# A change to a kernel

A Trainium2 kernel in raw Bass. Each change is traced through the code before it is run; then its result is given, and at the end why.

## The inputs

From the reference program:

~~~python
D_MODEL = 1024
BATCH = 1
SEQ = 256
DEPTH = 1
GDN_HEADS = 8
GDN_DK = 128
GDN_DV = 128
GDN_CONV = 4
GDN_CHUNK = 64
MLA_HEADS = 8
MLA_Q_RANK = 384
MLA_KV_RANK = 256
MLA_NOPE = 128
MLA_ROPE = 64
MLA_V = 128
ROPE_THETA = 10000.0
Q_BLOCK = 128
D_FF = 2816
FFN_CONV = 3
EPS = 1e-6
SPLIT_SIZES = (
    3 * GDN_HEADS * GDN_DK if GDN_DK == GDN_DV else 2 * GDN_HEADS * GDN_DK + GDN_HEADS * GDN_DV,
    GDN_HEADS * GDN_DV,
    GDN_HEADS,
    GDN_HEADS,
    MLA_Q_RANK,
    MLA_KV_RANK,
    MLA_ROPE,
    D_MODEL,
    D_MODEL,
)
D_IN = sum(SPLIT_SIZES)
DEPTH_2 = 2
GRID_W = 64
CTX_LEN = 256
N_MIXERS = 2
N_A = (DEPTH_2 + 1) // 2
N_B = DEPTH_2 // 2
D_MIX = D_MODEL
CHUNK = 128
CM_GROUPS = 8
CM_GROUP_DIM = D_MIX // CM_GROUPS
SSM_GROUP = 16
SSM_GROUPS = D_MIX // SSM_GROUP
SSM_STATE = 64
PEER_HEADS = 8
PEER_KEYS = 128
PEER_EXPERTS = PEER_KEYS * PEER_KEYS
PEER_TOPK = 16
PEER_DKEY = 512
PEER_DHALF = PEER_DKEY // 2
PEER_BLOCK = 128
N_MOD = 6
def setup_inputs(seed=0):
    out = dict(first_inputs(seed))
    for name, value in second_inputs(seed + 1).items():
        if name != "x":
            out[name + "_2"] = value
    return out
def setup_inputs(seed=0):
    import zlib
    import numpy as np
    out = dict(_drawn_inputs(seed))
    spreads = {}
    factors = {'gdn_norm_g': 3.792,
     'mla_q_norm_g': 8.0,
     'mla_kv_norm_g': 7.974,
     'ctx_2': 64.0,
     'c_ctx_2': 64.0,
     'ada_b_2': 2.897,
     'norm1_g_2': 8.0,
     'norm2_g_2': 8.0,
     'final_g_2': 7.37,
     'cm_ln_g_2': 8.0,
     'cm_ln_b_2': 8.0,
     'cm_b_s_2': 8.0,
     'ssm_lam_re_2': 64.0,
     'ssm_lam_im_2': 27.096,
     'ssm_log_step_2': 37.6,
     'ssm_b_re_2': 40.2,
     'ssm_b_im_2': 43.168,
     'ssm_c_re_2': 41.184,
     'ssm_c_im_2': 39.248,
     'peer_w_q_2': 3.431,
     'peer_keys_2': 3.439,
     'peer_u_2': 3.793,
     'peer_v_2': 3.412}
    for name, (base, spread) in spreads.items():
        noise = np.random.default_rng([zlib.crc32(name.encode()), seed]).standard_normal(out[name].shape)
        drawn = base * np.exp(spread * noise) if base else spread * noise
        out[name] = __import__('jax').numpy.asarray(drawn.astype(out[name].dtype))
    for name, factor in factors.items():
        out[name] = (out[name] * factor).astype(out[name].dtype)
    return out
~~~

## The kernel

This version passes the check below. Parts that the changes do not touch are left out, as marked.

~~~python
from contextlib import ExitStack
import numpy as np
import concourse.bass as bass
from concourse import mybir
F32 = mybir.dt.float32
U32 = mybir.dt.uint32
F32R = mybir.dt.float32r
ALU = mybir.AluOpType
ACT = mybir.ActivationFunctionType
AX = mybir.AxisListType.X
P = 128
D = 1024
KD_ = D // P
S = 256
# ... lines 15 to 18 left out
RING = 4
SLOT = 1024
NEXP = 128
TOPK = 16
NG = 64
NCH = 32
LEVELS = 7
PI_, PM_, PO_, PB_, PC_, NPAR = 0, 16, 46, 62, 94, 142
# ... lines 27 to 38 left out
NCOLS = _n
# ... lines 40 to 51 left out
class Line:
    def __init__(self, eng, sem_of, chain):
        self.eng, self.sem_of, self.chain = eng, sem_of, chain
        self.base, self.k = 0, 0
        self.given, self.taken = {}, {}
        self.lin = 0
        self.slots = 0
    def do(self, ins):
        self.k += 1
        ins.then_inc(self.chain, 1)
        self.eng.wait_ge(self.chain, self.base + self.k)
    def give(self, ins, name):
        n = self.given[name] = self.given.get(name, 0) + 1
        ins.then_inc(self.sem_of(name), 1)
        self.eng.wait_ge(self.sem_of(name), n)
    def mark(self, ins, name):
        self.given[name] = self.given.get(name, 0) + 1
        ins.then_inc(self.sem_of(name), 1)
    def take(self, name):
        n = self.taken[name] = self.taken.get(name, 0) + 1
        self.eng.wait_ge(self.sem_of(name), n)
    def loop(self, count, per):
        start, b0 = self.k, self.base
        assert b0 == 0
        with self.eng.Fori(0, count) as i:
            self.base = start + i * per
            self.k = 0
            yield i
            assert self.k == per, (self.k, per)
        self.base, self.k = 0, start + count * per
def build(nc, io):
    ctx = ExitStack()
    with ctx:
        sems = {}
        def sem(name):
            if name not in sems:
                sems[name] = ctx.enter_context(nc.semaphore(name))
            return sems[name]
        sb = lambda name, shape, dt=F32: ctx.enter_context(nc.sbuf_tensor(name, shape, dt))
        T0 = NCOLS + 4864 + 64
        ring = sb("ring", [P, RING, SLOT])
        with nc.sbuf_tensor("rows_split", [P, 2, 2, SLOT], F32R) as t:
            SPL = t[:, :, :, :]
        X = sb("X", [P, KD_, 2 * S])[:, :, :]
        with nc.sbuf_tensor("input_split", [P, 2, KD_, S], F32R) as t:
            HR = t[:, :, :, :]
        H = sb("H", [P, KD_, 2 * S])[:, :, :]
        arena = sb("arena", [P, 32768])
        CFR = sb("coef_split", [P, 2, 2, S], F32R)[:, :, :, :]
        small = sb("small", [P, T0 + 576])
        psum = ctx.enter_context(nc.psum_tensor("psum", [P, 4096], F32))
        def view(t, off, *shape, parts=P):
            n = int(np.prod(shape))
            a = t[0:parts, off:off + n]
            if len(shape) == 2:
                return a.rearrange("p (a b) -> p a b", a=shape[0])
            if len(shape) == 3:
                return a.rearrange("p (a b c) -> p a b c", a=shape[0], b=shape[1])
            if len(shape) == 4:
                return a.rearrange("p (a b c d) -> p a b c d", a=shape[0], b=shape[1], c=shape[2])
            return a
        A = lambda off, *shape, parts=P: view(arena, off, *shape, parts=parts)
        PS = lambda off, *shape, parts=P: view(psum, off, *shape, parts=parts)
        bank = lambda b: psum[:, 512 * b:512 * b + 512]
# ... lines 116 to 121 left out
        ident, ones, iota = col("ident", 0, P), col("ones", 0, P), col("iota", 0, P)
        E0 = NCOLS
        assert NCOLS + NCOLS1 <= E0 + 2816
        MOD = view(small, T0, 2, 48, 2)
        SA = view(small, T0 + 192, 2, 2, 8, 2)
        CS = view(small, T0 + 256, 8, 2)
        R1 = view(small, E0 + 2816, 512)
        R2 = view(small, E0 + 3328, 512)
        NGC = view(small, T0 + 272, 2, 8)
        TSUM = view(small, T0 + 288, 16)
        TMAX = view(small, T0 + 304, 16)
# ... lines 133 to 155 left out
        AT = A(29696, 16, P)
        ROWS = A(31744, 4, S, parts=8)
# ... lines 158 to 170 left out
        SC = A(20480, 8, 384)
# ... lines 172 to 178 left out
        SQX2 = A(0, 8, 2 * S)
# ... lines 180 to 184 left out
        QT = A(0, 32, S)
        HT = A(28672, 8, S)
# ... lines 187 to 193 left out
        TS = A(18432, 16, 16)
# ... lines 195 to 199 left out
        G = A(0, NEXP, S)
        K3 = view(small, E0, 3, S)
        EA = view(small, E0 + 768, 2, 8, P)
        EB = view(small, E0 + 2816, 2, 8, P)
# ... lines 204 to 209 stand in the diff
        PW = A(14336, 9, 2, NG)
        TP = A(16384, 24, NG)
        LAM = A(16384 + 24 * NG, 3, NG)
        TB1, TB2 = A(18432, NG, 16), A(19456, NG, 16)
        G0 = E0 + 1792
        PARS = view(small, G0, NPAR)
        WCI = view(small, G0 + 142, 2, P)
        WCM = view(small, G0 + 398, 2, P)
        WW = view(small, G0 + 654, 2, 240)
        WT1 = view(small, G0 + 1134, 240)
        WT2 = view(small, G0 + 1374, 240)
# ... lines 221 to 231 left out
        ST1 = view(small, E0 + 128, 2, NG)
        ST2 = view(small, E0 + 256, 2, NG)
        YT = A(20480, 8, S)
        SG = A(22528, 8, S)
# ... lines 236 to 241 stand in the diff
            a = nseg(names[0])[0]
# ... lines 243 to 261 stand in the diff
            pool.dma_start(RAW, io["ssm_b"]).then_inc(sem("ssm_loaded"), 16)
            pool.dma_start(RAWC, io["ssm_c"]).then_inc(sem("ssm_loaded"), 16)
            pool.dma_start(LAM, io["ssm_lam"]).then_inc(sem("ssm_loaded"), 16)
# ... lines 265 to 271 stand in the diff
            pool.wait_ge(sem("lags_stored"), 32 * NG)
            def batch(src, q):
                pool.dma_start(MB[:, q % 2].rearrange("p g r n -> p g (r n)"), src[8 * (q % 8):8 * (q % 8) + 8].rearrange("g p n -> p g n"))\
# ... lines 275 to 277 left out
            for t in range(8):
                for q in range(4):
                    pool.dma_start(TOEP[:, 16 * q:16 * q + 16, t, :],
                                   io["lags"][16 * q:16 * q + 16, 16 * (7 - t):16 * (7 - t) + P, :]
                                   .rearrange("g p c -> p g c")).then_inc(sem("toep_loaded"), 16)
# ... lines 283 to 289 stand in the diff
                sp.dma_start(dst, src).then_inc(sem(name), 16)
            load(X[:, :, 0:S], io["x"])
            load(small[:, 0:NCOLS], io["cols"])
            load(small[:, NCOLS:NCOLS + NCOLS1], io["cols1"])
            load(X[:, :, S:2 * S], io["ctx"])
            n = 0
            nb = 0
            fast = 0
            behind = 0
            def fill(src, m):
                sp.dma_start(ring[:, m % RING, :], src).then_inc(sem(f"slot_loaded{m % RING}"), 16)
            def one(src):
                nonlocal n, nb, behind
                if behind:
                    sp.wait_ge(sem("u_low"), NEXP * fast)
                    sp.wait_ge(sem("v_low"), NEXP * fast)
                    behind -= 1
                elif n >= RING:
# ... lines 308 to 316 stand in the diff
                    with sp.Fori(0, count // RING) as i:
                        for b in range(RING):
                            sp.wait_ge(sem("slot_begun"), i * RING + (nb + b - RING + 2))
                            fill(io["w"][i * RING + (a + b)], n + b)
                    n, nb = n + count, nb + count
                    continue
                u, v = io["u"][a], io["v"][a]
# ... lines 324 to 339 stand in the diff
                    sp.wait_ge(sem("u_low"), n0 + j)
                    fill(u[j + 1], n)
                    if j == 2:
                        sp.wait_ge(sem("v_low"), n0 + 1)
                    fill(v[j], n + 1)
                    n += 2
                with sp.Fori(1, (NEXP - 2) // 2) as i:
                    for b in range(2):
                        sp.wait_ge(sem("u_low"), i * 2 + (n0 + b + 1))
                        fill(u[i * 2 + (b + 2)], n + 2 * b)
                        sp.wait_ge(sem("v_low"), i * 2 + (n0 + b))
# ... lines 351 to 353 left out
                sp.wait_ge(sem("v_low"), NEXP * fast - 2)
# ... lines 355 to 361 left out
        def _(pe):
            L = Line(pe, sem, sem("pe_chain"))
            mm = pe.matmul
            def arrived(w):
                pe.wait_ge(sem(f"slot_loaded{w % RING}"), 16 * (w // RING + 1))
            def evacuated():
                pe.wait_ge(sem("lin_free"), L.lin)
            def linear(tiles, kt, rhs, n, m=P):
                w0, l0 = L.slots, L.lin
# ... lines 371 to 383 left out
                            last.then_inc(sem("slot_begun"), 1)
# ... lines 385 to 513 left out
                            last.then_inc(sem("slot_begun"), 1)
# ... lines 515 to 519 left out
            for h in range(NH):
                for c, (a, n) in enumerate(((0, P), (P, S))):
                    q = slice(P * c, P * c + P)
                    mm(bank(h)[:, a:a + n], QN[:, h, q], KN[:, h, 0:n], start=(c == 0), stop=False,
                       skip_group_check=True)
                    last = mm(bank(h)[:, a:a + n], QP[:, h // 2, q], KPP[:, h % 2, 0:n], start=False, stop=True,
                              skip_group_check=True)
# ... lines 527 to 550 left out
            w0 = L.slots
            def ada(q, i=None):
                for k in range(8):
# ... lines 554 to 558 left out
                    for f in range(2):
                        last = mm(bank(2 * (q % 2) + f)[0:2, :], CS[:, k, :],
                                  ring[:, w % RING, 512 * f:512 * f + 512], start=(k == 0), stop=(k == 7))
                        if f == 0:
                            last.then_inc(sem("slot_begun"), 1)
# ... lines 564 to 569 left out
                    ada(b, i)
            L.slots += 96
            pe.wait_ge(sem("ada_evacuated"), 12)
# ... lines 573 to 585 stand in the diff
                                      start=(k == 0 and (w, x) == (0, 0)), stop=(k == 7 and w == 1))
# ... lines 587 to 612 stand in the diff
                    arrived(L.slots)
                    for q in range(4):
                        for i in range(2):
                            for d in range(2):
# ... lines 617 to 620 left out
                                if q == 0 and i == 0 and d == 0:
                                    last.then_inc(sem("slot_begun"), 1)
# ... lines 623 to 627 left out
                for m in range(3):
                    for i in range(2):
                        last = pe.transpose(PS(S * m + P * i, P), KK[:, m, P * i:P * i + P], ident)
# ... lines 631 to 637 stand in the diff
                        last = mm(PS(1024 * b + P * t, P), EB[:, b, t, :], EA[:, b, t, :], start=(t % 4 == 0),
                                  stop=True, skip_group_check=True)
                    last.then_inc(sem("gates_built"), 1)
                for b in range(2):
                    build(32 * p + b, b, True)
                with pe.Fori(1, 16) as i:
# ... lines 644 to 710 stand in the diff
            linear(16, 8, H, 512)
            evacuated()
            rowsum(Z[:, 8:16, :], 8, 512, None)
# ... lines 714 to 722 left out
            for h in range(8):
                for n in range(4):
# ... lines 725 to 728 left out
                        last.then_inc(sem("slot_begun"), 1)
                    last = mm(o, ones[0:1, :], BS[:, P * h:P * h + P], start=False, stop=True,
                              skip_group_check=True)
# ... lines 732 to 756 left out
            for q in range(8):
# ... lines 758 to 760 left out
                for g in range(8):
                    for r in range(2):
                        last = mm(PS(1024 * (q % 4) + P * g + 64 * r, 64), MB[:, q % 2, g, r, :],
                                  UG[:, 8 * q + g, :], start=(g % 4 == 0 and r == 0), stop=True,
                                  skip_group_check=True)
# ... lines 766 to 770 left out
            for q in range(8):
# ... lines 772 to 774 left out
                for g in range(8):
# ... lines 776 to 779 left out
                    for r in range(2):
                        last = mm(o, HS[:, :, r, gg], MB[:, q % 2, g, r, :], start=False, stop=(r == 1),
                                  skip_group_check=True)
# ... lines 783 to 797 left out
        def _(act):
# ... lines 799 to 801 left out
            def evacuate(tiles, fn):
                l0 = L.lin
                turns = L.loop(tiles // 2, 0) if tiles >= 8 else [0]
                for i in turns:
                    for b in range(2):
                        act.wait_ge(sem("lin_ready"), i * 2 + (l0 + b + 1))
                        fn(i * 2 + b, bank(b)).then_inc(sem("lin_free"), 1)
                act.wait_ge(sem("lin_free"), l0 + tiles)
                L.lin += tiles
            def others(tiles):
                L.lin += tiles
            def norm(src, dst, ready):
                if ready:
                    L.take(ready)
                L.give(f(dst, src, ACT.Square), "squares")
                root(R1[:, 0:src.shape[2]], R2[:, 0:src.shape[2]])
# ... lines 818 to 873 left out
            norm(X[:, :, 0:S], SQX, None)
            others(FT)
            act.wait_ge(sem("lin_free"), L.lin)
            L.give(f(UF[:, 0:FK, :], UF[:, 0:FK, :], ACT.Silu), "ffn_gate")
# ... lines 878 to 884 stand in the diff
                        act.wait_ge(sem("up_ready"), j + n0)
                    copy(SPL[:, 0, 0, :], ring[:, w % RING, :]).then_inc(sem("u_high"), 1)
                def high_v(j, w, i=None, first=False):
                    arrived(w, i)
                    if not first:
                        act.wait_ge(sem("coef_used"), j + n0)
                    copy(SPL[:, 1, 0, :], ring[:, w % RING, :]).then_inc(sem("v_high"), 1)
                def arrived(w, i):
                    v = 16 * (w // RING + 1)
                    act.wait_ge(sem(f"slot_loaded{w % RING}"), v if i is None else i * 16 + v)
                def gelu(j, b, first=False):
                    act.wait_ge(sem("up_ready"), j + (n0 + 1))
# ... lines 897 to 946 stand in the diff
                        act.wait_ge(sem("inj_stored"), g * 16)
                    copy(STGI, bank(6)[:, 0:S].rearrange("p (r m) -> p r m", r=2)).then_inc(sem("inj_evacuated"), 1)
                    act.wait_ge(sem("inj_evacuated"), g + 1)
                    act.dma_start(io["inj"][g], STGI.rearrange("p r m -> p (r m)")).then_inc(sem("inj_stored"), 16)
                    act.wait_ge(sem("cm_ready"), g + 1)
                    act.dma_start(io["cm"][g], WCM.rearrange("p r m -> p (r m)")).then_inc(sem("cm_stored"), 16)
                def lags(g, first=False):
                    act.wait_ge(sem("lags_turned"), g + 1)
                    if not first:
                        act.wait_ge(sem("lags_stored"), g * 32)
                    copy(STGK, bank(7)[:, 0:32].rearrange("p (m c) -> p m c", m=2)).then_inc(sem("lags_evacuated"), 1)
# ... lines 958 to 978 stand in the diff
            L.take("ssm_angle")
            L.do(f(TP[:, 6, :], TP[:, 1, :], ACT.Exp))
            L.do(f(TP[:, 7, :], TP[:, 4, :], ACT.Sin))
            L.give(f(TP[:, 8, :], TP[:, 5, :], ACT.Sin), "ssm_trig")
            with act.Fori(0, 6) as i:
                for b in range(2):
                    act.wait_ge(sem("ada_ready"), i * 2 + (b + 1))
                    copy(MR[:, i * 2 + b, :], PS(1024 * b, D, parts=2)).then_inc(sem("ada_evacuated"), 1)
# ... lines 987 to 1019 left out
            peer(2, 0)
            norm(X[:, :, 0:S], SQX, None)
        @block.vector
# ... lines 1023 to 1033 stand in the diff
                for i in turns:
                    for b in range(2):
                        dve.wait_ge(sem("lin_ready"), i * 2 + (l0 + b + 1))
                        fn(i * 2 + b, bank(b), b).then_inc(sem("lin_free"), 1)
                dve.wait_ge(sem("lin_free"), l0 + tiles)
                L.lin += tiles
# ... lines 1040 to 1046 left out
            def norm(src, g, dst, kt, inv, n=S):
                inv_var(inv, bank(7)[:, 0:n], R1[:, 0:n])
                for k in range(kt):
                    last = stt(dst[:, k, :], src[:, k, :], g[:, k:k + 1], R2[:, 0:n], ALU.mult, ALU.mult)
                return last
            def scalar_of(name, t, k=0, per=1):
                return small[:, bass.ds(t * per + (COLS[name][0] + k), 1)]
            def conv(taps, name, dst):
                def fn(t, ps, b):
                    w = lambda j: scalar_of(name, t, j, taps)
                    L.do(ts(dst[:, t, :], ps[:, 0:S], w(taps - 1), None, ALU.mult))
                    for j in range(1, taps):
                        ins = stt(dst[:, t, j:S], ps[:, 0:S - j], w(taps - 1 - j), dst[:, t, j:S],
# ... lines 1060 to 1076 left out
            for c in range(2):
                t = slice(P * c, P * c + P)
                ins = ts(ROWS[:, 3, t], ROWS[:, 1, t], -1.0, ROWS[:, 1, P * c + P - 1:P * c + P],
# ... lines 1080 to 1091 left out
            for h in range(NH):
                for c in range(2):
                    d = DEC[:, h, P * c:P * c + P]
                    ins = ts(d, d, NGC[:, c, h:h + 1], 0.0, ALU.add, ALU.min)
# ... lines 1096 to 1250 left out
            for l in range(2):
                for w in range(2):
                    g = over(col("norm2" if w else "norm1", 8 * l, 8), 2, 2)
                    ins = stt(SA[:, l, w], MOD[:, l, 24 * w + 8:24 * w + 16, :], 1.0, g, ALU.add, ALU.mult)
            L.give(ins, "mods_used")
            def modulated(l, w, halves):
# ... lines 1257 to 1259 left out
                for c in range(halves):
                    for k in range(8):
                        h = H[:, k, S * c:S * c + S]
                        ins = ts(h, h, SA[:, l, w, k, c:c + 1], MOD[:, l, 24 * w + k, c:c + 1], ALU.mult, ALU.add)
                L.give(ins, "normed")
            def top16(rows):
# ... lines 1266 to 1268 left out
                         lambda v, x, s, w: dve.max(v[:, 8:16], w),
                         lambda v, x, s, w: dve.max_index(x[:, 8:16], v[:, 8:16], w))
                for step in steps:
# ... lines 1272 to 1281 stand in the diff
                    dve.wait_ge(sem("gelu_done"), j + (n0 + 1))
                    L.do(tt(CT[:, b, :], AC[:, b, :], G[:, j, :], ALU.mult))
                    if not first:
                        dve.wait_ge(sem("coef_used"), j + (n0 - 1))
                    L.do(cp(CFR[:, b, 0, :], CT[:, b, :]))
                    tt(CFR[:, b, 1, :], CT[:, b, :], CFR[:, b, 0, :].bitcast(F32), ALU.subtract)\
                        .then_inc(sem("coef_ready"), 1)
                low(0, 0, w0)
                low(0, 1, w0 + 1)
                coef(0, 0, True)
                low(1, 0, w0 + 2)
                w1 = w0 + 3
                low(0, 2, w1)
                coef(1, 1, True)
                low(1, 1, w1 + 1)
                low(0, 3, w1 + 2)
                coef(2, 0)
                low(1, 2, w1 + 3)
                for i in L.loop((NEXP - 2) // 2 - 1, 4):
                    for b in range(2):
                        low(0, i * 2 + (b + 4), w1 + 2 * b)
                        coef(i * 2 + (b + 3), 1 - b)
                        low(1, i * 2 + (b + 3), w1 + 2 * b + 1)
                coef(NEXP - 1, 1)
# ... lines 1306 to 1320 stand in the diff
                    others(8)
                    L.take("key_scores")
                    top16([(SV[:, i, 4 * s + q, :], IDX[:, i, 4 * s + q, :],
                            bank(2 + 2 * (s % 2) + i)[:, P * q:P * q + P], WK[:, 4 * i + q, :])
                           for i in range(2) for q in range(4)])
                    hs = slice(2 * s, 2 * s + 2)
                    for i in range(2):
                        ins = tt(cand[:, i, hs], over(sv[:, i, hs, 0, :], 16, 3), over(sv[:, i, hs, 1, :], 16, 2),
# ... lines 1329 to 1352 left out
                def onehots(n, b, t0, first):
                    if not first:
                        dve.wait_ge(sem("gates_built"), n - 1)
# ... lines 1356 to 1415 stand in the diff
                dve.wait_ge(sem("coef_used"), NEXP * p + NEXP)
                for d in range(8):
                    x = X[:, d, off:off + S]
                    ins = stt(x, PS(1024 + S * d, S), MOD[:, l, 40 + d, c:c + 1], x, ALU.mult, ALU.add)
# ... lines 1420 to 1428 left out
            for k in range(8):
                ins = ts(zv[:, k, :], zv[:, k, :], col("ln_g", k), col("ln_b", k), ALU.mult, ALU.add)
# ... lines 1431 to 1435 left out
            def add_gated(t, ps, b):
                for c in range(2):
                    x = X[:, t, S * c:S * c + S]
                    g = small[:, bass.ds(t * 2 + (T0 + 2 * 16 + c), 1)]
                    ins = stt(x, ps[:, S * c:S * c + S], g, x, ALU.mult, ALU.add)
                return ins
            evacuate(8, add_gated, 0)
            dve.wait_ge(sem("par_stored"), 16)
# ... lines 1444 to 1467 left out
            for d in range(8):
                ins = stt(YT[:, d, :].rearrange("p (n s) -> p n s", s=8),
# ... lines 1470 to 1480 left out
FIRST_ROW = (SEGS["q0"][0] + 36, SEGS["q0"][0] + 72 + 2 * NEXP, SEGS["q0"][0] + 132 + 4 * NEXP)
# ... lines 1482 to 1534 left out
        "up": slots(tiles(a["w_up"][0])), "down": slots(tiles(a["w_down"][0])),
# ... lines 1536 to 1546 left out
    stream = np.concatenate([seg[n] for n in SEGS])
# ... lines 1548 to 1555 left out
        "iota": np.tile(np.arange(P, dtype=f), (P, 1)), "norm_mix": by_feature(a["norm_mix_g"][0]),
# ... lines 1557 to 1587 left out
    io = {n: nc.dram_tensor(f"in_{n}", x.shape, mybir.dt.from_np(x.dtype), kind="ExternalInput").ap()
          for n, x in arrays.items()}
    io["out"] = nc.dram_tensor("out_x", (P, KD_, S), F32, kind="ExternalOutput").ap()
    for n, shape in (("parked", (P, KD_ * 2 * S)), ("par", (P, NG * NPAR)), ("inj", (NG, P, S)), ("cm", (NG, P, S)), ("lags", (NG, 240, 16))):
        io[n] = nc.dram_tensor(f"scratch_{n}", shape, F32, kind="Internal").ap()
# ... lines 1593 to 1595 left out
~~~

## The check

Each version is built for the chip and then run in the instruction-level simulator with its race detector on. The run must end, and the outputs must be finite and agree with the reference within bounds. A version can fail by a data race, a semaphore race, a deadlock, NaN or inf, wrong values, a read of memory that it has not written, or a refusal by the build. The simulator fills memory that was never written with NaN and refuses most reads of bytes that still belong to an earlier tile. The race detector takes semaphore waits and drains, with what follows from them, as order. Queue order serves between TensorE's matmuls and transposes, except in the row-tile case below; on another engine it does not order a compute instruction's write after an earlier compute instruction's read, whatever the distance. It also counts as data races, when nothing orders them, two engines on one PSUM bank and 32-partition quadrant, reads included; two matmuls from different row tiles of one tiling mode into one bank and quadrant; and two Pool instructions in which different Q7 cores both read or both write the same 16 partitions, the cores being counted from each operand's start partition. A wait on an engine's compute instruction covers its earlier compute instructions. Most reads of SBUF or PSUM bytes last written under another tensor's name are refused, padding included.

## Change 1, to the kernel above

~~~diff
--- before.py
+++ after.py
@@ -204,6 +204,7 @@
         AC = view(small, E0 + 768, 2, S)
         CF = view(small, E0 + 1280, 2, S)
         KS = view(small, E0 + 4864, 2, 3, 8)
+        KS2 = view(small, E0 + 4912, 2, 8)
         PAR = A(20480, NG, NPAR)
         RAW = A(29568, 2, NG, 16)
         RAWC = A(12288, 2, NG, 16)
@@ -236,6 +237,11 @@
         TMPX = A(24576, 2, S)
         CT = CF
         out_t = A(0, 8, S)
+        def over(a, n, at):
+            a = a.unsqueeze(at)
+            shape = list(a.shape)
+            shape[at] = n
+            return a.to_broadcast(shape)
         nseg = lambda name: SEGS[name]
         stream = []
         def seg(*names):
@@ -243,19 +249,35 @@
             b = nseg(names[-1])[0] + nseg(names[-1])[1]
             stream.append(("w", a, b - a))
         seg("in", "q0")
-        stream.append(("uv", 0, True))
+        stream.append(("uv", 0, 0))
         seg("q0", "q0")
-        stream.append(("uv", 0, False))
+        stream.append(("uv", 0, 0))
         seg("ssm_in", "q1")
-        stream.append(("uv", 1, True))
+        stream.append(("uv", 1, 0))
         block = ctx.enter_context(nc.Block())
         @block.gpsimd
         def _(pool):
-            def park(n):
-                pool.wait_ge(sem("input_parts"), n + 1)
+            L = Line(pool, sem, sem("pool_chain"))
+            def peer(p, beside=None):
+                pool.wait_ge(sem("input_parts"), p + 1)
                 pool.dma_start(io["parked"], X.rearrange("p d t -> p (d t)")).then_inc(sem("x_parked"), 16)
-                pool.wait_ge(sem("x_parked"), 16 * n + 16)
-                pool.wait_ge(sem("coef_used"), (NEXP, 3 * NEXP)[n])
+                pool.wait_ge(sem("chosen_evacuated"), p + 1)
+                def onehots(n, b, t0, first):
+                    if not first:
+                        pool.wait_ge(sem("gates_built"), n - 1)
+                    L.do(pool.tensor_copy(KS2[:, b], K3[:, 1, bass.ds(t0, 8)]))
+                    for t in range(8):
+                        last = pool.tensor_scalar(EB[:, b, t, :], iota, KS2[:, b, t:t + 1], None, ALU.is_equal)
+                    last.then_inc(sem("key_rows_ready"), 1)
+                for b in range(2):
+                    onehots(32 * p + b, b, 8 * b, True)
+                for i in L.loop(15, 2):
+                    for b in range(2):
+                        onehots(i * 2 + (32 * p + 2 + b), b, i * 16 + (16 + 8 * b), False)
+                if beside:
+                    beside()
+                pool.wait_ge(sem("x_parked"), 16 * p + 16)
+                pool.wait_ge(sem("coef_used"), NEXP * (p + 1))
                 pool.dma_start(X.rearrange("p d t -> p (d t)"), io["parked"]).then_inc(sem("x_back"), 16)
             pool.dma_start(H[:, :, S:2 * S], io["pos"]).then_inc(sem("pos_loaded"), 16)
             pool.wait_ge(sem("x_normed"), 1)
@@ -265,7 +287,46 @@
             pool.dma_start(BS, io["bs"]).then_inc(sem("bs_loaded"), 16)
             pool.wait_ge(sem("par_ready"), 1)
             pool.dma_start(io["par"], PAR.rearrange("p g n -> p (g n)")).then_inc(sem("par_stored"), 16)
-            park(0)
+            pool.wait_ge(sem("par_stored"), 16)
+            peer(0)
+            RE, IM = ((0, 0), (1, 1), ALU.subtract), ((0, 1), (1, 0), ALU.add)
+            def outer(out, pw, mat, n, how):
+                a = [over(PARS[:, pw + n * r:pw + n * r + n], 16, 2) for r in range(2)]
+                m = [over(PARS[:, mat + 16 * r:mat + 16 * r + 16], n, 1) for r in range(3 if mat == PC_ else 2)]
+                t1 = WT1[:, 0:16 * n].rearrange("p (n c) -> p n c", c=16)
+                t2 = WT2[:, 0:16 * n].rearrange("p (n c) -> p n c", c=16)
+                (p1, m1), (p2, m2), op = how
+                pool.tensor_tensor(t1, a[p1], m[m1], ALU.mult)
+                L.do(pool.tensor_tensor(t2, a[p2], m[m2], ALU.mult))
+                return pool.tensor_tensor(out.rearrange("p (n c) -> p n c", c=16), t1, t2, op)
+            def injection(g, first=False):
+                if not first:
+                    pool.wait_ge(sem("lags_turned"), g)
+                pool.dma_start(PARS, io["par"][:, bass.ds(g * NPAR, NPAR)]).then_inc(sem("par_loaded"), 16)
+                pool.wait_ge(sem("par_loaded"), g * 16 + 16)
+                if not first:
+                    pool.wait_ge(sem("inj_turned"), g)
+                    pool.wait_ge(sem("cm_stored"), g * 16)
+                L.do(outer(WCI[:, 0, :], PI_, PB_, 8, RE))
+                outer(WCI[:, 1, :], PI_, PB_, 8, IM).then_inc(sem("inj_ready"), 1)
+                pool.wait_ge(sem("inj_ready"), g + 1)
+                L.do(outer(WCM[:, 0, :], PO_, PC_, 8, RE))
+                outer(WCM[:, 1, :], PO_, PC_, 8, ((0, 2), (1, 0), ALU.subtract)).then_inc(sem("cm_ready"), 1)
+                pool.wait_ge(sem("cm_ready"), g + 1)
+            def lags(g, first=False):
+                if not first:
+                    pool.wait_ge(sem("lags_turned"), g)
+                L.do(outer(WW[:, 0, :], PM_, PB_, 15, RE))
+                outer(WW[:, 1, :], PM_, PB_, 15, IM).then_inc(sem("lags_ready"), 1)
+                pool.wait_ge(sem("lags_ready"), g + 1)
+            def matrices():
+                pool.wait_ge(sem("gates_evacuated"), 64)
+                injection(0, True)
+                lags(0, True)
+                for i in L.loop(NG - 1, 9):
+                    injection(i + 1)
+                    lags(i + 1)
+            peer(1, matrices)
             pool.wait_ge(sem("acc_evacuated"), 2)
             pool.wait_ge(sem("inj_stored"), 16 * NG)
             pool.wait_ge(sem("cm_stored"), 16 * NG)
@@ -283,7 +344,7 @@
             for q in range(2, 16):
                 pool.wait_ge(sem("injected" if q < 10 else "y_ready"), q - 1 if q < 10 else q - 9)
                 batch(io["inj"] if q < 8 else io["cm"], q)
-            park(1)
+            peer(2)
         @block.sync
         def _(sp):
             def load(dst, src, name="inputs_loaded"):
@@ -308,9 +369,8 @@
                     sp.wait_ge(sem("slot_begun"), nb - RING + 2)
                 fill(src, n)
                 n, nb = n + 1, nb + 1
-            for kind, a, split in stream:
+            for kind, a, count in stream:
                 if kind == "w":
-                    count = split
                     while count % RING or n < RING or behind:
                         one(io["w"][a])
                         a, count = a + 1, count - 1
@@ -324,16 +384,6 @@
                 one(u[0])
                 one(u[1])
                 one(v[0])
-                if not split:
-                    with sp.Fori(0, (NEXP - 2) // 2) as i:
-                        for b in range(2):
-                            sp.wait_ge(sem("slot_begun"), i * 4 + (nb + 2 * b - RING + 2))
-                            fill(u[i * 2 + (b + 2)], n + 2 * b)
-                            sp.wait_ge(sem("slot_begun"), i * 4 + (nb + 2 * b - RING + 3))
-                            fill(v[i * 2 + (b + 1)], n + 2 * b + 1)
-                    n, nb = n + 2 * (NEXP - 2), nb + 2 * (NEXP - 2)
-                    one(v[NEXP - 1])
-                    continue
                 nb -= 3
                 n0 = NEXP * fast
                 for j in (1, 2):
@@ -573,13 +623,13 @@
             for t in range(96):
                 last = pe.transpose(PS(2048 + 2 * t, 2), MR[:, t // 8, P * (t % 8):P * (t % 8) + P], ident[0:2, 0:2])
             L.mark(last, "mods_ready")
-            def split_experts(n0, s0):
+            def split_experts(n0, matrices):
                 parts = ((0, 0), (0, 1), (1, 0))
                 L.take("input_parts")
                 def up(j, b, first=False):
                     if not first:
                         pe.wait_ge(sem("gelu_done"), j + (n0 - 1))
-                    pe.wait_ge(sem("u_low"), j + (s0 + 1))
+                    pe.wait_ge(sem("u_low"), j + (n0 + 1))
                     for k in range(8):
                         for w, x in parts:
                             last = mm(bank(b)[:, 0:S], SPL[:, 0, w, P * k:P * k + P], HR[:, x, k, :],
@@ -587,26 +637,48 @@
                     last.then_inc(sem("up_ready"), 1)
                 def down(j, b, first=False):
                     pe.wait_ge(sem("coef_ready"), j + (n0 + 1))
-                    pe.wait_ge(sem("v_low"), j + (s0 + 1))
+                    pe.wait_ge(sem("v_low"), j + (n0 + 1))
                     for d in range(8):
                         for w, x in parts:
                             last = mm(PS(1024 + S * d, S), SPL[:, 1, w, P * d:P * d + P], CFR[:, b, x, :],
                                       start=(first and d % 2 == 0 and (w, x) == (0, 0)), stop=False,
                                       skip_group_check=True)
                     last.then_inc(sem("coef_used"), 1)
+                def injection(g, first=False):
+                    pe.wait_ge(sem("inj_ready"), g + 1)
+                    if not first:
+                        pe.wait_ge(sem("inj_evacuated"), g)
+                    for r in range(2):
+                        last = pe.transpose(bank(6)[:, P * r:P * r + P], WCI[:, r, :], ident)
+                    last.then_inc(sem("inj_turned"), 1)
+                def lags(g, first=False):
+                    pe.wait_ge(sem("lags_ready"), g + 1)
+                    if not first:
+                        pe.wait_ge(sem("lags_evacuated"), g)
+                    for m in range(2):
+                        for r in range(2):
+                            last = mm(bank(7)[:, 16 * m:16 * m + 16], WW[:, r, 112 * m:112 * m + P],
+                                      PARS[:, PC_ + 32 * r:PC_ + 32 * r + 16], start=(m == 0 and r == 0),
+                                      stop=(r == 1), skip_group_check=True)
+                    last.then_inc(sem("lags_turned"), 1)
                 up(0, 0, True)
                 up(1, 1, True)
                 down(0, 0, True)
+                if matrices:
+                    injection(0, True)
+                    lags(0, True)
                 with pe.Fori(0, (NEXP - 2) // 2) as i:
                     for b in range(2):
                         up(i * 2 + (b + 2), b)
                         down(i * 2 + (b + 1), 1 - b)
+                        if matrices:
+                            (lags if b else injection)(i + 1)
                 down(NEXP - 1, 1)
             def peer(p, off):
                 rowsum(SQX2, 8, S)
                 L.take("normed")
                 for s in range(4):
-                    linear(8, 8, HT if p != 1 else H, S)
+                    linear(8, 8, HT, S)
                     evacuated()
                     if s >= 2:
                         L.take("key_scores_used")
@@ -631,7 +703,8 @@
                 L.mark(last, "chosen_turned")
                 L.take("chosen_evacuated")
                 def build(n, b, first):
-                    pe.wait_ge(sem("onehots_ready"), n + 1)
+                    pe.wait_ge(sem("gate_rows_ready"), n + 1)
+                    pe.wait_ge(sem("key_rows_ready"), n + 1)
                     if not first:
                         pe.wait_ge(sem("gates_evacuated"), n - 1)
                     for t in range(8):
@@ -644,67 +717,8 @@
                     for b in range(2):
                         build(i * 2 + (32 * p + b), b, False)
                 pe.wait_ge(sem("gates_evacuated"), 32 * p + 32)
-                w0, n0 = L.slots, NEXP * p
-                if p != 1:
-                    split_experts(n0, NEXP * (p // 2))
-                    L.slots += 2 * NEXP
-                    L.take("acc_evacuated")
-                    return
-                def up(j, b, r, wait, first=False):
-                    wait()
-                    if not first:
-                        pe.wait_ge(sem("gelu_done"), j + (n0 - 1))
-                    for k in range(8):
-                        last = mm(bank(b)[:, 0:S], ring[:, r % RING, P * k:P * k + P], H[:, k, 0:S],
-                                  start=(k == 0), stop=(k == 7))
-                        if k == 0:
-                            last.then_inc(sem("slot_begun"), 1)
-                    last.then_inc(sem("up_ready"), 1)
-                def down(j, b, r, wait, first=False):
-                    wait()
-                    pe.wait_ge(sem("coef_ready"), j + (n0 + 1))
-                    for d in range(8):
-                        last = mm(PS(1024 + S * d, S), ring[:, r % RING, P * d:P * d + P], CF[:, b, :],
-                                  start=(first and d % 2 == 0), stop=False, skip_group_check=True)
-                        if d == 0:
-                            last.then_inc(sem("slot_begun"), 1)
-                    last.then_inc(sem("coef_used"), 1)
-                def injection(g, first=False):
-                    pe.wait_ge(sem("inj_ready"), g + 1)
-                    if not first:
-                        pe.wait_ge(sem("inj_evacuated"), g)
-                    for r in range(2):
-                        last = pe.transpose(bank(6)[:, P * r:P * r + P], WCI[:, r, :], ident)
-                    last.then_inc(sem("inj_turned"), 1)
-                def lags(g, first=False):
-                    pe.wait_ge(sem("lags_ready"), g + 1)
-                    if not first:
-                        pe.wait_ge(sem("lags_evacuated"), g)
-                    for m in range(2):
-                        for r in range(2):
-                            last = mm(bank(7)[:, 16 * m:16 * m + 16], WW[:, r, 112 * m:112 * m + P],
-                                      PARS[:, PC_ + 32 * r:PC_ + 32 * r + 16], start=(m == 0 and r == 0),
-                                      stop=(r == 1), skip_group_check=True)
-                    last.then_inc(sem("lags_turned"), 1)
-                up(0, 0, w0, lambda: arrived(w0), True)
-                up(1, 1, w0 + 1, lambda: arrived(w0 + 1), True)
-                down(0, 0, w0 + 2, lambda: arrived(w0 + 2), True)
-                if p == 1:
-                    injection(0, True)
-                    lags(0, True)
-                w1 = w0 + 3
-                with pe.Fori(0, (NEXP - 2) // 2) as i:
-                    def arrived_in_loop(w):
-                        pe.wait_ge(sem(f"slot_loaded{w % RING}"), i * 16 + 16 * (w // RING + 1))
-                    for b in range(2):
-                        w = w1 + 2 * b
-                        up(i * 2 + (b + 2), b, w, lambda: arrived_in_loop(w))
-                        down(i * 2 + (b + 1), 1 - b, w + 1, lambda: arrived_in_loop(w + 1))
-                        if p == 1:
-                            (lags if b else injection)(i + 1)
-                w = w1 + 2 * (NEXP - 2)
-                down(NEXP - 1, 1, w, lambda: arrived(w))
-                L.slots = w + 1
+                split_experts(NEXP * p, p == 1)
+                L.slots += 2 * NEXP
                 L.take("acc_evacuated")
             rowsum(SQX2, 8, 512)
             L.take("normed")
@@ -878,7 +892,7 @@
             others(8)
             act.wait_ge(sem("lin_free"), L.lin)
             norm(X[:, :, 0:S], SQX, None)
-            def split_experts(n0, s0, w0):
+            def split_experts(n0, w0, matrices):
                 def high_u(j, w, i=None, first=False):
                     arrived(w, i)
                     if not first:
@@ -897,50 +911,6 @@
                     if not first:
                         act.wait_ge(sem("coef_ready"), j + (n0 - 1))
                     f(AC[:, b, :], bank(b)[:, 0:S], ACT.Gelu_apprx_tanh).then_inc(sem("gelu_done"), 1)
-                act.wait_ge(sem("x_parked"), 16 * (s0 // NEXP) + 16)
-                high_u(0, w0, first=True)
-                high_u(1, w0 + 1)
-                gelu(0, 0, True)
-                high_v(0, w0 + 2, first=True)
-                w1 = w0 + 3
-                high_u(2, w1)
-                gelu(1, 1, True)
-                high_v(1, w1 + 1)
-                high_u(3, w1 + 2)
-                gelu(2, 0)
-                high_v(2, w1 + 3)
-                with act.Fori(1, (NEXP - 2) // 2) as i:
-                    for b in range(2):
-                        high_u(i * 2 + (b + 2), w1 + 2 * b, i)
-                        gelu(i * 2 + (b + 1), 1 - b)
-                        high_v(i * 2 + (b + 1), w1 + 2 * b + 1, i)
-                gelu(NEXP - 1, 1)
-                high_v(NEXP - 1, w1 + 2 * (NEXP - 2))
-            def peer(p, off):
-                norm(X[:, :, off:off + S], SQX2[:, :, 0:S], None)
-                for s in range(4):
-                    evacuate(8, lambda t, ps: copy(QT[:, t + 8 * s, :], ps[:, 0:S]))
-                L.take("gate_args")
-                L.give(f(TS, TS, ACT.Exp), "gate_exp")
-                def gates(n, b, t0):
-                    act.wait_ge(sem("gates_built"), n + 1)
-                    copy(G[:, :, bass.ds(t0, 8)], PS(1024 * b, 8, P).rearrange("p t j -> p j t"))\
-                        .then_inc(sem("gates_evacuated"), 1)
-                with act.Fori(0, 16) as i:
-                    for b in range(2):
-                        gates(i * 2 + (32 * p + b), b, i * 16 + 8 * b)
-                n0 = NEXP * p
-                if p != 1:
-                    split_experts(n0, NEXP * (p // 2), FIRST_ROW[p])
-                    L.take("acc_evacuated")
-                    return
-                def gelu(j, b, first):
-                    act.wait_ge(sem("up_ready"), j + (n0 + 1))
-                    if not first:
-                        act.wait_ge(sem("coef_ready"), j + (n0 - 1))
-                    f(AC[:, b, :], bank(b)[:, 0:S], ACT.Gelu_apprx_tanh).then_inc(sem("gelu_done"), 1)
-                def load_par(g):
-                    act.dma_start(PARS, io["par"][:, bass.ds(g * NPAR, NPAR)]).then_inc(sem("par_loaded"), 16)
                 def injection(g, first=False):
                     act.wait_ge(sem("inj_turned"), g + 1)
                     if not first:
@@ -958,21 +928,47 @@
                     act.wait_ge(sem("lags_evacuated"), g + 1)
                     act.dma_start(io["lags"][g, 0:P], STGK[:, 0, :]).then_inc(sem("lags_stored"), 16)
                     act.dma_start(io["lags"][g, P:240], STGK[16:P, 1, :]).then_inc(sem("lags_stored"), 16)
-                if p == 1:
-                    act.wait_ge(sem("par_stored"), 16)
-                    load_par(0)
+                act.wait_ge(sem("x_parked"), 16 * (n0 // NEXP) + 16)
+                high_u(0, w0, first=True)
+                high_u(1, w0 + 1)
                 gelu(0, 0, True)
+                high_v(0, w0 + 2, first=True)
+                w1 = w0 + 3
+                high_u(2, w1)
                 gelu(1, 1, True)
-                if p == 1:
+                high_v(1, w1 + 1)
+                high_u(3, w1 + 2)
+                gelu(2, 0)
+                if matrices:
                     injection(0, True)
                     lags(0, True)
-                with act.Fori(1, NEXP // 2) as i:
-                    if p == 1:
-                        load_par(i)
+                high_v(2, w1 + 3)
+                with act.Fori(1, (NEXP - 2) // 2) as i:
                     for b in range(2):
-                        gelu(i * 2 + b, b, False)
-                        if p == 1:
+                        high_u(i * 2 + (b + 2), w1 + 2 * b, i)
+                        gelu(i * 2 + (b + 1), 1 - b)
+                        high_v(i * 2 + (b + 1), w1 + 2 * b + 1, i)
+                        if matrices:
                             (lags if b else injection)(i)
+                gelu(NEXP - 1, 1)
+                high_v(NEXP - 1, w1 + 2 * (NEXP - 2))
+                if matrices:
+                    injection(NG - 1)
+                    lags(NG - 1)
+            def peer(p, off):
+                norm(X[:, :, off:off + S], SQX2[:, :, 0:S], None)
+                for s in range(4):
+                    evacuate(8, lambda t, ps: copy(QT[:, t + 8 * s, :], ps[:, 0:S]))
+                L.take("gate_args")
+                L.give(f(TS, TS, ACT.Exp), "gate_exp")
+                def gates(n, b, t0):
+                    act.wait_ge(sem("gates_built"), n + 1)
+                    copy(G[:, :, bass.ds(t0, 8)], PS(1024 * b, 8, P).rearrange("p t j -> p j t"))\
+                        .then_inc(sem("gates_evacuated"), 1)
+                with act.Fori(0, 16) as i:
+                    for b in range(2):
+                        gates(i * 2 + (32 * p + b), b, i * 16 + 8 * b)
+                split_experts(NEXP * p, FIRST_ROW[p], p == 1)
                 L.take("acc_evacuated")
             act.wait_ge(sem("ssm_loaded"), 48)
             L.give(f(TP[:, 0, :], LAM[:, 2, :], ACT.Exp), "ssm_step")
@@ -1023,11 +1019,6 @@
         def _(dve):
             L = Line(dve, sem, sem("dve_chain"))
             tt, ts, stt, cp = dve.tensor_tensor, dve.tensor_scalar, dve.scalar_tensor_tensor, dve.tensor_copy
-            def over(a, n, at):
-                a = a.unsqueeze(at)
-                shape = list(a.shape)
-                shape[at] = n
-                return a.to_broadcast(shape)
             def evacuate(tiles, fn, per):
                 l0 = L.lin
                 turns = L.loop(tiles // 2, 2 * per) if tiles >= 8 else [0]
@@ -1272,10 +1263,10 @@
                     for row in rows[:-1]:
                         step(*row)
                     L.do(step(*rows[-1]))
-            def split_experts(n0, s0, w0):
+            def split_experts(n0, w0):
                 def low(u, j, w):
                     name = "uv"[u]
-                    dve.wait_ge(sem(name + "_high"), j + (s0 + 1))
+                    dve.wait_ge(sem(name + "_high"), j + (n0 + 1))
                     tt(SPL[:, u, 1, :], ring[:, w % RING, :], SPL[:, u, 0, :].bitcast(F32), ALU.subtract)\
                         .then_inc(sem(name + "_low"), 1)
                 def coef(j, b, first=False):
@@ -1306,15 +1297,13 @@
                 low(1, NEXP - 1, w1 + 2 * (NEXP - 2))
             def peer(p, l, off, c):
                 inv_var(1.0 / D, bank(7)[:, 0:S], R1[:, 0:S])
-                ht = HT if p != 1 else H[:, :, 0:S]
-                L.do(tt(ht, X[:, :, off:off + S], over(R2[:, 0:S], 8, 1), ALU.mult))
+                L.do(tt(HT, X[:, :, off:off + S], over(R2[:, 0:S], 8, 1), ALU.mult))
                 for k in range(8):
-                    ins = ts(ht[:, k, :], ht[:, k, :], SA[:, l, 1, k, c:c + 1], MOD[:, l, 24 + k, c:c + 1],
+                    ins = ts(HT[:, k, :], HT[:, k, :], SA[:, l, 1, k, c:c + 1], MOD[:, l, 24 + k, c:c + 1],
                              ALU.mult, ALU.add)
                 L.give(ins, "normed")
-                if p != 1:
-                    L.do(cp(HR[:, 0], HT))
-                    L.give(tt(HR[:, 1], HT, HR[:, 0].bitcast(F32), ALU.subtract), "input_parts")
+                L.do(cp(HR[:, 0], HT))
+                L.give(tt(HR[:, 1], HT, HR[:, 0].bitcast(F32), ALU.subtract), "input_parts")
                 sv = SV.rearrange("p i (h k) a -> p i h k a", k=2)
                 cand = CAND.rearrange("p (i h) (a b) -> p i h a b", i=2, a=16)
                 for s in range(4):
@@ -1356,60 +1345,17 @@
                     L.do(cp(KS[:, b], K3[:, :, bass.ds(t0, 8)]))
                     for t in range(8):
                         k = lambda m: KS[:, b, m, t:t + 1]
-                        ts(EA[:, b, t, :], iota, k(0), k(2), ALU.is_equal, ALU.mult)
-                        last = ts(EB[:, b, t, :], iota, k(1), None, ALU.is_equal)
-                    last.then_inc(sem("onehots_ready"), 1)
+                        last = ts(EA[:, b, t, :], iota, k(0), k(2), ALU.is_equal, ALU.mult)
+                    last.then_inc(sem("gate_rows_ready"), 1)
                 for b in range(2):
                     onehots(32 * p + b, b, 8 * b, True)
                 for i in L.loop(15, 2):
                     for b in range(2):
                         onehots(i * 2 + (32 * p + 2 + b), b, i * 16 + (16 + 8 * b), False)
-                n0 = NEXP * p
-                def coef(j, b, first):
-                    dve.wait_ge(sem("gelu_done"), j + (n0 + 1))
-                    if not first:
-                        dve.wait_ge(sem("coef_used"), j + (n0 - 1))
-                    tt(CF[:, b, :], AC[:, b, :], G[:, j, :], ALU.mult).then_inc(sem("coef_ready"), 1)
                 dve.wait_ge(sem("gates_evacuated"), 32 * p + 32)
-                RE, IM = ((0, 0), (1, 1), ALU.subtract), ((0, 1), (1, 0), ALU.add)
-                def outer(out, pw, mat, n, how):
-                    a = [over(PARS[:, pw + n * r:pw + n * r + n], 16, 2) for r in range(2)]
-                    m = [over(PARS[:, mat + 16 * r:mat + 16 * r + 16], n, 1) for r in range(3 if mat == PC_ else 2)]
-                    t1 = WT1[:, 0:16 * n].rearrange("p (n c) -> p n c", c=16)
-                    t2 = WT2[:, 0:16 * n].rearrange("p (n c) -> p n c", c=16)
-                    (p1, m1), (p2, m2), op = how
-                    tt(t1, a[p1], m[m1], ALU.mult)
-                    L.do(tt(t2, a[p2], m[m2], ALU.mult))
-                    return tt(out.rearrange("p (n c) -> p n c", c=16), t1, t2, op)
-                def injection(g, first=False):
-                    dve.wait_ge(sem("par_loaded"), g * 16 + 16)
-                    if not first:
-                        dve.wait_ge(sem("inj_turned"), g)
-                        dve.wait_ge(sem("cm_stored"), g * 16)
-                    L.do(outer(WCI[:, 0, :], PI_, PB_, 8, RE))
-                    outer(WCI[:, 1, :], PI_, PB_, 8, IM).then_inc(sem("inj_ready"), 1)
-                    dve.wait_ge(sem("inj_ready"), g + 1)
-                    L.do(outer(WCM[:, 0, :], PO_, PC_, 8, RE))
-                    outer(WCM[:, 1, :], PO_, PC_, 8, ((0, 2), (1, 0), ALU.subtract)).then_inc(sem("cm_ready"), 1)
-                    dve.wait_ge(sem("cm_ready"), g + 1)
-                def lags(g, first=False):
-                    if not first:
-                        dve.wait_ge(sem("lags_turned"), g)
-                    L.do(outer(WW[:, 0, :], PM_, PB_, 15, RE))
-                    outer(WW[:, 1, :], PM_, PB_, 15, IM).then_inc(sem("lags_ready"), 1)
-                    dve.wait_ge(sem("lags_ready"), g + 1)
-                if p != 1:
-                    split_experts(n0, NEXP * (p // 2), FIRST_ROW[p])
-                    dve.wait_ge(sem("x_back"), 16 * (p // 2) + 16)
-                else:
-                    coef(0, 0, True)
-                    coef(1, 1, True)
-                    injection(0, True)
-                    lags(0, True)
-                    for i in L.loop(NEXP // 2 - 1, 9):
-                        for b in range(2):
-                            coef(i * 2 + (2 + b), b, False)
-                            (lags if b else injection)(i + 1)
+                split_experts(NEXP * p, FIRST_ROW[p])
+                dve.wait_ge(sem("x_back"), 16 * p + 16)
+                if p == 1:
                     dve.wait_ge(sem("inj_stored"), 16 * NG)
                     dve.wait_ge(sem("cm_stored"), 16 * NG)
                     dve.wait_ge(sem("lags_stored"), 32 * NG)
~~~

### Trace

1. Hunks in diff order.
- `KS2` is a new [P,2,8] view of `small` at E0+4912.
- `over` moves to the outer scope. All three `uv` entries lose their flag.
- `park` becomes Pool's `peer`: park X, build `EB`, optionally run `matrices`, restore X. Pool gets a `Line` on `pool_chain`, `key_rows_ready`, the `PARS` load, and `outer`/`injection`/`lags`.
- SP loses the unsplit expert loop.
- PE: `split_experts` serves all p. It gains `injection` (bank 6) and `lags` (bank 7), and `build` waits on two semaphores.
- ACT: `split_experts` serves all p with the two evacuations woven in. The PARS load goes.
- DVE: p=1 uses HT and HR, and the `EB` work and matrix work go.

2. Space. KS ends at E0+4864+48 = E0+4912, and KS2 ends at E0+4928. T0 = NCOLS+4864+64 = E0+4928, where MOD begins, so the fit is exact. Whether an unprinted view also claims those 16 columns is not shown. STGI and STGK lie in left-out lines as well.

3. EB by Pool: is K3 written before it is read? Pool waits `chosen_evacuated` p+1, which PE also takes once per pass. ACT's printed peer does not give it, so the K3 copy is in DVE's left-out lines. R1/R2 overlap EB at E0+2816..3840, but their use in the norm precedes `normed`, hence the choosing. K3[:,1,ds] and KS2[:,b] are both [P,8]. `L.do` waits for the copy before the eight `tensor_scalar` read KS2 as a pointer scalar. All operands are SBUF fp32 starting at partition 0, so no Pool core crosses another's partitions.

4. EB and KS2 reuse. For n=2, Pool waits `gates_built` 1, so build(0) has run, and build(0) waited `key_rows_ready` 1. That count comes from the last `tensor_scalar` of n=0, so both EB[0] and the reads of KS2[0] are finished. A middle trip, n=48 in p=1, waits 47, which is build 46. The last, n=63, waits 62, which is build 61 with the same b. At n=32 no wait is written, but Pool has passed `coef_used` 128. K3's rewrite by DVE in p=1 follows `x_back` 16, which Pool issues after all its K3 copies were waited for. These orders hold.

5. Line counts on Pool. `loop(15,2)`: one `do` per onehots, two per trip. `loop(NG-1,9)`: each `outer` has one inner `do`. Injection has four outers and two wrapping `do`, so 6. Lags has two outers and one wrapping, so 3. The sum is 9. `base` is 0 at each entry, since `loop` leaves it so.

6. X under SPL in p=1. SPL and X share bytes. Is X saved in time? Pool waits `input_parts` 2, which DVE gives after the HR split, past all reads of X. It then parks; ACT waits `x_parked` 16*(128//128)+16 = 32 before `high_u(0)`. The write to `parked` follows DVE's wait on `x_back` 16, so the p=0 restore has read it. The restore waits `coef_used` 256, the last down. DVE adds into X only after `x_back` 32. All of X is rewritten under its own name.

7. HR and H share bytes too. Could a later reader of H find HR's data? In p=1 the old code kept only H[:,:,0:S], and HR from p=0 already filled the other half. The printed next writer, `modulated`, scales H in place after left-out lines that must produce it. No printed reader depends on p=1's H. HT in p=1 sits where G lies, but its last reader, `linear`, precedes the G writes, as `evacuated` and the gates order it.

8. Expert counters. n0 = 128p in PE, ACT and DVE; SP uses `n0 = NEXP * fast`, with fast now expected to be 0, 1, 2. The increment itself is left out, but two split passes already relied on it. Rows: FIRST_ROW[1] = q0+72+256, which is q0+36 plus 256 experts plus another 36, the stream's order. FIRST_ROW[2] adds 256+60. The removed PE `slot_begun` increments go with the removed SP waits. With N counted slots before p=1, three `one` calls wait up to N, `nb -= 3` returns to N, and the later catch-up uses `u_low` and `v_low`. PE adds `2 * NEXP` to `L.slots`, equal to the old count.

9. Matrix buffers. PARS..WT2 span E0+1792..E0+3406, over EA and EB. Pool waits `gates_evacuated` 64 first, so both gate builds of p=1 are over. AC and CF end at E0+1792, so they stay clear. Reload of PARS for g waits `lags_turned` g, so PE has read PC_. Pool's own readers were waited through `inj_ready`, `cm_ready` and `lags_ready`. The load is then waited at 16g+16, and io["par"] was stored under `par_stored` 16.
   - WCI waits `inj_turned` g, WCM waits `cm_stored` 16g, WW waits `lags_turned` g.
   - WT1/WT2: inside `outer` the second product's `do` covers the first. Each sum is waited before the next outer, except between WCI[1] or WCM[1] and what follows, where `inj_ready`/`cm_ready` waits stand.

   Correction: no exception remains, since those waits are the closing ones.

10. PSUM. up uses banks 0–1, down 1024..3071 is banks 2–5, injection bank 6, lags bank 7. ACT copies bank 6 after `inj_turned`, and PE rewrites it after `inj_evacuated` g. Bank 7 is likewise guarded. Bank 7's earlier rowsum reader finished before `normed`. Pool has no PSUM operand, which the Trainium skill's PSUM page forbids.

11. Could PE, ACT, DVE and Pool lock? First trips: ACT does high_u(3) before its injection(0). high_u(3) needs up(2), and PE reaches up(2) after injection(0) and lags(0), both needing only Pool, which needs `gates_evacuated` 64. So up(2) runs. ACT then does gelu(2), injection(0), lags(0), high_v(2), which waits for down(1); its inputs are ready. PE injection(1) needs `inj_evacuated` 1 and `inj_ready` 2. Pool for the latter needs `lags_turned` 1 and `cm_stored` 16, both available from ACT's earlier injection(0).
    - Middle, i=1: high_u(4) needs up(3), after PE injection(1): done. high_u(5) needs up(4), after PE lags(1), which needs `lags_evacuated` 1: done. i=2: high_u(6) needs up(5), after PE injection(2), needing ACT injection(1): done the trip before.
    - Last: PE i=62 does injection(63) after ACT injection(62), then up(127), down(126), lags(63) after ACT lags(62). ACT's tail does gelu(127), high_v(127) on down(126), injection(63), lags(63). Counts reach 64 each, and 32*64 for `lags_stored`.

    Pool then waits `coef_used` 256 and restores X; nothing in the matrix loop needs that restore.

12. Legality. `PARS` is now loaded by a Pool DMA with a loop-register offset, a plain copy, which the DMA page's software path allows in kind; the Trainium skill does not say how register offsets behave there. The stride-0 operands of `outer` broadcast fp32 in SBUF. p=2's EA/EB over the matrix buffers follow `inj_stored`, `cm_stored` and `lags_stored`.

13. Weighing. No fault was met on the printed lines. The riskiest new access is Pool's reload of PARS under PE's lags reads, closed by `pool.wait_ge(sem("lags_turned"), g)`. Remaining doubt: unseen views near KS2 and STGI, and Pool's dynamic DMA. The forecast is a pass.

Verdict before the run: it passes the check (chance of passing: 82 in 100).

### Result

The version passed the check.

## Why change 1 passed

A near version was refused by the build:

~~~text
AssertionError: tensor_tensor on nc.gpsimd: is_equal with in0 dt.float32, in1 dt.float32 and out dt.float32 has no Pool-engine datapath: with a floating-point out the Pool engine runs only pow, or add, subtract and mult on floating-point inputs (neuron-cc: NCC_IBIR766 "the Pool engine only supports pow/add/subtract/mult for float TensorTensor", or NCC_IXCG966 / NCC_IXCG083 when in0 is a 32- or 64-bit integer); use nc.vector.tensor_tensor
  line 257, in build: @block.gpsimd
  line 288, in _: peer(0)
  line 270, in peer: onehots(32 * p + b, b, 8 * b, True)
  line 267, in onehots: pool.tensor_tensor(EB[:, b], over(iota, 8, 1), over(K3[:, 1, bass.ds(t0, 8)], P, 2),
~~~

From that version to this one:

~~~diff
--- before.py
+++ after.py
@@ -205,4 +205,5 @@
         CF = view(small, E0 + 1280, 2, S)
         KS = view(small, E0 + 4864, 2, 3, 8)
+        KS2 = view(small, E0 + 4912, 2, 8)
         PAR = A(20480, NG, NPAR)
         RAW = A(29568, 2, NG, 16)
@@ -265,9 +266,11 @@
                     if not first:
                         pool.wait_ge(sem("gates_built"), n - 1)
-                    pool.tensor_tensor(EB[:, b], over(iota, 8, 1), over(K3[:, 1, bass.ds(t0, 8)], P, 2),
-                                       ALU.is_equal).then_inc(sem("key_rows_ready"), 1)
+                    L.do(pool.tensor_copy(KS2[:, b], K3[:, 1, bass.ds(t0, 8)]))
+                    for t in range(8):
+                        last = pool.tensor_scalar(EB[:, b, t, :], iota, KS2[:, b, t:t + 1], None, ALU.is_equal)
+                    last.then_inc(sem("key_rows_ready"), 1)
                 for b in range(2):
                     onehots(32 * p + b, b, 8 * b, True)
-                with pool.Fori(0, 15) as i:
+                for i in L.loop(15, 2):
                     for b in range(2):
                         onehots(i * 2 + (32 * p + 2 + b), b, i * 16 + (16 + 8 * b), False)
@@ -321,5 +324,5 @@
                 injection(0, True)
                 lags(0, True)
-                for i in L.loop(NG - 1, 3 * 2 - 1 - 1 + 1):
+                for i in L.loop(NG - 1, 9):
                     injection(i + 1)
                     lags(i + 1)
~~~

The easiest place to break was moving the one-hot rows to Pool. This version keeps the comparison as eight calls of `pool.tensor_scalar(EB[:, b, t, :], iota, KS2[:, b, t:t + 1], None, ALU.is_equal)`, each comparing `iota` with a [P, 1] scalar.

The near version did the same comparison as one `pool.tensor_tensor` with `over(iota, 8, 1)` and a broadcast of `K3`. Its build stopped there: with a floating-point out, Pool's `tensor_tensor` runs only pow, add, subtract and mult, so `is_equal` has no datapath. That rule comes from the message. The pass shows that `tensor_scalar` with `is_equal` builds. The Pool `tensor_tensor` calls in `outer` use only `mult`, `subtract` and `add`, which the message allows.

The scalar form reads `KS2`, written by `L.do(pool.tensor_copy(...))`, whose wait orders that write before the eight reads. Within a pass, rewriting `KS2` and `EB` is held by `gates_built` at n - 1. `KS2` has 2*8 = 16 columns, from E0+4912 to E0+4928, ending exactly at `T0`. The pass is a build and simulator result; a chip was not run.

The trace in hindsight. The forecast was right, but the trace never tested the one property on which the near version fell: step 3 checked only dtype, memory and partitions of the Pool comparison, and step 12 listed legality without `is_equal`.

False: step 8, "256 experts", where a pass has 128 experts (`NEXP`) and the 256 are their `u` and `v` rows. Step 9, "both gate builds of p=1", where p=1 has 32 builds. Step 11, "both available from ACT's earlier injection(0)": `lags_turned` 1 comes from PE's `lags(0)`; only `cm_stored` 16 comes from ACT.

Steps 2, 3, 7 and 8 leaned in part on left-out lines. In the simulator, the pass settles the doubts about views near `KS2`, STGI and the Pool DMA with a register offset.

To carry over. When elementwise work moves from Vector to Pool, check each pair of instruction and ALU op against what Pool runs for that dtype: here float `is_equal` was refused as `tensor_tensor` and accepted as `tensor_scalar` with a [P, 1] operand.
